# A change to a kernel

A Trainium2 kernel in raw Bass. Each change is traced through the code before it is run; then its result is given, and at the end why.

## The inputs

From the reference program:

~~~python
D_MODEL = 1024
BATCH = 1
SEQ = 512
DEPTH = 2
N_MIXERS = 4
D_FF = 2816
NORM_EPS = 1e-6
N_SUBLAYERS = 3
N_ADA = 3 * N_SUBLAYERS
POOL_WINDOWS = (2, 4, 8, 16)
POOL_GROUP = D_MODEL // len(POOL_WINDOWS)
POOL_MAX_W = max(POOL_WINDOWS)
FOX_HEADS = 16
FOX_HEAD_DIM = D_MODEL // FOX_HEADS
FOX_BLOCK = 128
S5_GROUP = 16
S5_GROUPS = D_MODEL // S5_GROUP
S5_STATE = 64
S5_DT_MIN = 1e-3
S5_DT_MAX = 1e-1
CONV_WIDTH = 3
LAYERS_PER_MIXER = tuple(len(range(m, DEPTH, N_MIXERS)) for m in range(N_MIXERS))
HEAD_DIM = 64
A_HEADS = 8
B_HEADS = 4
DILATED_CONFIGS = ((128, 1), (512, 4), (2048, 16))
MAX_WINDOW = 2048
Q_BLOCK = 128
A_WIDTH = A_HEADS * HEAD_DIM
B_QK_WIDTH = B_HEADS * 2 * HEAD_DIM
B_V_WIDTH = B_HEADS * 2 * HEAD_DIM
ATTN_IN = 3 * A_WIDTH + 2 * B_QK_WIDTH + B_V_WIDTH
ATTN_OUT = A_WIDTH + B_V_WIDTH
ATTN_SPLITS = (A_WIDTH, 2 * A_WIDTH, 3 * A_WIDTH, 3 * A_WIDTH + B_QK_WIDTH, 3 * A_WIDTH + 2 * B_QK_WIDTH)
LRU_WIDTH = D_MODEL
LRU_BLOCKS = 8
def setup_inputs(seed=0):
    out = dict(first_inputs(seed))
    for name, value in second_inputs(seed + 1).items():
        if name != "x":
            out[name + "_2"] = value
    return out
def setup_inputs(seed=0):
    import zlib
    import numpy as np
    out = dict(_drawn_inputs(seed))
    spreads = {}
    factors = {'norm_g': 3.893,
     'pool_scale': 3.228,
     'fox_q_gain': 8.0,
     'fox_k_gain': 8.0,
     'attn_norm_2': 3.626,
     'a_q_norm_2': 32.708,
     'a_k_norm_2': 40.372,
     'b_q_norm_2': 7.292,
     'b_k_norm_2': 7.352,
     'b_sub_norm_2': 157.857,
     'b_lam_q1_2': 32.448,
     'b_lam_k1_2': 200.0,
     'rec_norm_2': 20.439,
     'rec_conv_b_2': 13.783,
     'rec_gate_a_b_2': 58.646,
     'rec_gate_x_b_2': 57.278,
     'ffn_norm_2': 18.45,
     'ffn_conv_b_2': 31.924}
    for name, (base, spread) in spreads.items():
        noise = np.random.default_rng([zlib.crc32(name.encode()), seed]).standard_normal(out[name].shape)
        drawn = base * np.exp(spread * noise) if base else spread * noise
        out[name] = __import__('jax').numpy.asarray(drawn.astype(out[name].dtype))
    for name, factor in factors.items():
        out[name] = (out[name] * factor).astype(out[name].dtype)
    return out
~~~

## The kernel

This version passes the check below. Parts that the changes do not touch are left out, as marked.

~~~python
from contextlib import ExitStack
import numpy as np
import concourse.bass as bass
from concourse import mybir
F32, F32R, BF16, I32 = mybir.dt.float32, mybir.dt.float32r, mybir.dt.bfloat16, mybir.dt.int32
ALU = mybir.AluOpType
ACT = mybir.ActivationFunctionType
S, D, KT = 512, 1024, 8
DFF, FFN2 = 2816, 3072
NSUB = 6
ADA = 3 * D
EPS = 1e-6
RING = 4
HEADS, HD = 16, 64
MASKED = -1e30
RSQRT_SEED = float(0x5F3759DF)
# ... lines 17 to 30 stand in the diff
    NCOL += _w
# ... lines 32 to 50 stand in the diff
    seq.append(("finish", {}))
    at = dict(c=0, g=0, n=0, x=0, e=0, cv=0, q=0, a=0, o=0)
    plan = []
    for kind, f in seq:
        st = dict(f, kind=kind, **at)
        plan.append(st)
        add = dict(c=0, g=0, n=0, x=0, e=0, cv=0, q=0, a=0, o=0)
# ... lines 58 to 61 left out
        elif kind == "ffn":
            for ng, nt in f["halves"]:
                add["c"] += 4 * ng + nt
                add["g"] += ng + 2
                add["e"] += ng
                add["x"] += 6
# ... lines 68 to 74 stand in the diff
            add.update(g=1, a=HEADS, o=KT - 1)
        elif kind == "project":
            add.update(c=8, g=2, x=6)
        elif kind == "rec":
# ... lines 79 to 83 left out
    for st, after in zip(plan, plan[1:] + [None]):
# ... lines 85 to 88 left out
def build(nc, A, out, upto=None):
    plan, NCH = make_plan(upto)
    ctx = ExitStack()
    with ctx:
        def sb(name, shape, dt=F32, at=None):
            return (at or ctx).enter_context(nc.sbuf_tensor(name, shape, dt))
        def sem(name):
            return ctx.enter_context(nc.semaphore(name))
        raw = sb("raw", [128, RING, 1024])
        wh = sb("wh", [128, RING, 1024], F32R)
        wl = sb("wl", [128, RING, 1024], F32R)
        X = sb("X", [128, KT, S])
        HH = sb("HH", [128, KT, S], F32R)
        HL = sb("HL", [128, KT, S], F32R)
        with ExitStack() as hidden:
            AH = sb("AH", [128, 12, S], F32R, hidden)
            AL = sb("AL", [128, 12, S], F32R, hidden)
        arena = sb("arena", [128, 12 * 1024])
        acc = sb("acc", [128, 2, ADA])
        piece = sb("piece", [128, 2, PIECE])
        with ExitStack() as temps:
            WK = sb("WK", [128, 4, S], F32, temps)
# ... lines 111 to 117 stand in the diff
        par = sb("par", [128, NCOL])
        ident = sb("ident", [128, 128])
        identb = sb("identb", [128, 128], BF16)
        maskb = sb("maskb", [128, 128], BF16)
# ... lines 122 to 124 left out
        mod = sb("mod", [128, NSUB, 24])
# ... lines 126 to 128 left out
        lam = sb("lam", [128, 8])
# ... lines 130 to 133 left out
        QB = arena[:, 0:4096].rearrange("p (k t) -> p k t", k=KT)
        KB = arena[:, 4096:8192].rearrange("p (k t) -> p k t", k=KT)
        VB = arena[:, 8192:12288].rearrange("p (k c) -> p k c", k=4)
        XIN = QB.rearrange("p k t -> p (k t)").rearrange("p (a c) -> p a c", a=4)
# ... lines 138 to 154 stand in the diff
            o = (4096 if t < 4 else 10240) + 512 * (t % 4)
            return arena[:, o:o + 512]
        def lru_i(t):
# ... lines 158 to 166 left out
        PS = [ctx.enter_context(nc.psum_tensor(f"PS{i}", [128, 4, 512], F32)) for i in range(2)]
        def attend_bank(b, g):
            return PS[(g + b // 4) % 2][:, b % 4, :]
        negcum = nc.dram_tensor("negcum", (HEADS, S), F32, kind="Internal").ap()
        raw_full = [sem(f"raw_full{r}") for r in range(RING)]
        ada0_in = [sem(f"ada0_in{i}") for i in range(4)]
        piece_in = [sem(f"piece_in{i}") for i in range(2)]
# ... lines 174 to 181 stand in the diff
            "xt_done", "x_ready", "sq_ready", "sq_added", "sq_used", "mean_ready"))
        seed_ready, root_ready, rb_ready = (sem(n) for n in (
            "seed_ready", "root_ready", "rb_ready"))
        ht_done, hh_done, h_ready, vec_step, act_step = (sem(n) for n in (
            "ht_done", "hh_done", "h_ready", "vec_step", "act_step"))
        gate_act, act_hi, a_ready, conv_base, tap_done, prod = (sem(n) for n in (
            "gate_act", "act_hi", "a_ready", "conv_base", "tap_done", "prod"))
        qk_square, qk_stat, qk_var, qk_root, qk_done, v_half = (sem(n) for n in (
            "qk_square", "qk_stat", "qk_var", "qk_root", "qk_done", "v_half"))
        f_neg, f_exp, cum_done, cum_out = (sem(n) for n in (
            "f_neg", "f_exp", "cum_done", "cum_out"))
        score_done, s_ready, p_ready, tr_done, pt_act, pt_vec = (sem(n) for n in (
            "score_done", "s_ready", "p_ready", "tr_done", "pt_act", "pt_vec"))
        pv_done, pv_read, sub_normed, o_turned, o_hi, o_ready = (sem(n) for n in (
# ... lines 196 to 203 stand in the diff
            "gate_used", "gates_done", "tanh_done", "exp_done", "t_read", "root_done"))
        ix_done, y_done, gelu_ready, y_prod, y_hi = (sem(n) for n in (
            "ix_done", "y_done", "gelu_ready", "y_prod", "y_hi"))
        out_rows, out_vec, out_act, out_done = (sem(n) for n in (
            "out_rows", "out_vec", "out_act", "out_done"))
        def P(name, i=0, n=1):
            c = COL[name] + i
            return par[:, c:c + n]
        def attn_scales(fox):
            return [0, 0, 1, 1] if fox else [2, 3, 4, 5]
        def qk_dst(fox, i):
            if fox:
                return (QB if i < 2 else KB)[:, 4 * (i % 2):4 * (i % 2) + 4, :]
            return (QB if i % 2 == 0 else KB)[:, 4 * (i // 2):4 * (i // 2) + 4, :]
# ... lines 218 to 227 stand in the diff
            for k in range(KT):
                if k >= 4:
                    sp.wait_ge(ada0_step, k - 3)
                sp.dma_start(ADA0[:, k % 4, :], A["ada_w"][0, k * 128:(k + 1) * 128, 0:2 * D]).then_inc(ada0_in[k % 4], 16)
# ... lines 232 to 244 left out
            rows = out[0].rearrange("(a p) c -> p a c", p=128)
            sp.wait_ge(out_rows, 1)
            sp.dma_start(rows[:, :, 0:512], XOUT[:, :, 0:512]).then_inc(out_done, 16)
            for a in range(4):
                sp.wait_ge(out_vec if a % 2 else out_act, a // 2 + 1)
                sp.dma_start(rows[:, a, 512:D], XOUT[:, a, 512:D]).then_inc(out_done, 16)
            sp.wait_ge(out_done, 80)
        @block.gpsimd
        def _(pl):
            pl.memset(ones[:, :], 1.0).then_inc(const_done, 1)
# ... lines 255 to 261 stand in the diff
            def load_piece(m):
                if m >= 2:
                    pl.wait_ge(pool_step, 2 * (m - 1))
# ... lines 265 to 271 left out
            for m, (s, k, c, n) in enumerate(pieces):
# ... lines 273 to 275 left out
                pl.wait_ge(piece_in[m % 2], 16 * (m // 2 + 1))
                pl.tensor_tensor(w, w, cond[:, k:k + 1].broadcast_to((128, n)), ALU.mult).then_inc(pool_step, 1)
                pl.wait_ge(pool_step, 2 * m + 1)
                if k == 0:
                    pl.tensor_copy(a, w).then_inc(pool_step, 1)
                else:
                    pl.tensor_tensor(a, a, w, ALU.add).then_inc(pool_step, 1)
                if k == KT - 1 and c + n == ADA:
                    pl.wait_ge(pool_step, 2 * m + 2)
# ... lines 285 to 299 stand in the diff
                        pl.wait_ge(cum_done, 1)
                        pl.dma_start(negcum, HT[0:HEADS, 0, :]).then_inc(cum_out, 16)
                        pl.wait_ge(cum_out, 16)
                    for h in range(HEADS):
                        a = st["a"] + h
                        if h >= 2:
                            pl.wait_ge(s_ready, 4 * (a - 1))
                        elif h == 0:
                            pl.wait_ge(qk_done, 2 * (st["q"]))
# ... lines 309 to 325 left out
        def _(act):
            at = dict(split=0)
            F = nc.scalar.activation
# ... lines 329 to 334 left out
            def split_until(n):
                while at["split"] < min(n, NCH):
                    split(at["split"])
                    at["split"] += 1
# ... lines 339 to 349 left out
            def square(nm, k):
                n = nm["n"]
                if k % 4 < 3:
                    act.wait_ge(x_ready, nm["x"] - 6 + (k // 4) * 3 + k % 4 + 1)
                else:
                    act.wait_ge(bank_free, nm["g"] - 1 + k // 4)
                if 3 <= k <= 6:
                    act.wait_ge(sq_added, 6 * n + k - 2)
                slot = SUM_SLOT if k == 0 else LAST_SLOT if k == 7 else (k - 1) % 2
                F(WK[:, slot, :], X[:, k, :], ACT.Square).then_inc(sq_ready, 1)
            def tilewise_tail(st, c, nt):
                nm = st["next"]
                for t in range(4):
                    split_until(c + chunks_to(nt, t) + RING - 1)
                    if nm:
                        for k in (range(4) if t == 0 else ()):
                            square(nm, k)
                        square(nm, 4 + t)
                if not nm:
                    split_until(c + nt // 2 + RING)
# ... lines 370 to 377 left out
            def hidden_group(st, e, g, c_end, cv, j, dt, it):
# ... lines 379 to 392 left out
                if st["conv"] is None:
                    act.wait_ge(bank_free, g + 1 + it * 2)
                else:
                    act.wait_ge(prod, cv + 1 + it * 2)
                dst = AH[:, dt:dt + 2, :] if isinstance(dt, int) else AH[:, bass.ds(dt, 2), :]
                F(dst, PR[:, :, :], ACT.Copy).then_inc(act_hi, 1)
            for st in plan:
                kind, c, g = st["kind"], st["c"], st["g"]
                if kind == "norm":
                    n = st["n"]
                    act.wait_ge(mean_ready, n + 1)
# ... lines 404 to 426 stand in the diff
                    for ng, nt in st["halves"]:
                        pairs = ng // 2
# ... lines 429 to 441 left out
                        for half in range(2):
                            if half == 1 and c + nt // 2 == c_last:
                                tilewise_tail(st, c, nt)
                            else:
                                split_until(c + nt // 2 + RING)
# ... lines 447 to 454 stand in the diff
                elif kind == "attproj":
                    if st["fox"]:
                        split_until(c + 1 + RING)
                        act.wait_ge(f_neg, 1)
                        F(WK[0:HEADS, 1, :], WK[0:HEADS, 0, :], ACT.Exp).then_inc(f_exp, 1)
                        act.wait_ge(cum_done, 1)
                        c, g = c + 1, g + 1
                    for i in range(4):
# ... lines 463 to 465 left out
                        dst = qk_dst(st["fox"], i)
# ... lines 467 to 585 left out
        def _(dve):
            at = dict(split=0, step=0)
            TT, TS, STT = nc.vector.tensor_tensor, nc.vector.tensor_scalar, nc.vector.scalar_tensor_tensor
            def link(ins):
                at["step"] += 1
                ins.then_inc(vec_step, 1)
                dve.wait_ge(vec_step, at["step"])
# ... lines 593 to 596 left out
            def split_until(n):
                while at["split"] < min(n, NCH):
                    split(at["split"])
                    at["split"] += 1
# ... lines 601 to 625 left out
            link(nc.vector.tensor_tensor_reduce(WK[:, 0, 0:64], P("lam", 0, 64), P("lam", 64, 64), 1.0, 0.0,
                                                ALU.mult, ALU.add, lam[:, 0:1]))
            nc.vector.tensor_tensor_reduce(WK[:, 0, 64:128], P("lam", 128, 64), P("lam", 192, 64), 1.0, 0.0,
                                           ALU.mult, ALU.add, lam[:, 1:2]).then_inc(lam_dot, 1)
# ... lines 630 to 640 left out
            def add_out(st, g, c_end, first, gate):
                dve.wait_ge(chunk_used, c_end)
                for t in range(4):
                    k = first + t
                    x, p = X[:, k, :], PS[g % 2][:, t, :]
                    if gate is None:
                        ins = TT(x, p, x, ALU.add)
                    else:
                        ins = STT(x, p, gate[:, k:k + 1], x, ALU.mult, ALU.add)
                    ins.then_inc(x_ready if t < 3 else bank_free, 1)
# ... lines 651 to 658 left out
            def add_square(nm, k):
                dve.wait_ge(sq_ready, 8 * nm["n"] + k + 1)
                if k > 1:
                    dve.wait_ge(sq_added, 6 * nm["n"] + k - 1)
                TT(WK[:, SUM_SLOT, :], WK[:, SUM_SLOT, :], WK[:, (k - 1) % 2, :], ALU.add).then_inc(sq_added, 1)
            def modulation(nm, i, g=None):
                s, ps = nm["s"], PS[(nm["g"] if g is None else g) % 2]
                dve.wait_ge(ada_sum, 2 * s + 1 + i)
                if i == 0:
                    link(TT(mod[:, s, 0:16], ps[:, 1, 0:16], P("adab", 24 * s, 16), ALU.add))
                    link(STT(mod[:, s, 8:16], mod[:, s, 8:16], 1.0, P("ng", KT * s, KT), ALU.add, ALU.mult))
                else:
                    gate = mod[:, s, 16:24]
                    half = 1.0 if s % 3 == 1 else 0.5
                    link(TT(gate, ps[:, 1, 16:24], P("adab", 24 * s + 16, 8), ALU.add))
                    link(TS(gate, gate, half, half, ALU.mult, ALU.add))
                    if s == 1:
                        link(TT(gate, gate, P("pscale", 0, KT), ALU.mult))
                if g is not None:
                    dve.sem_inc(gate_read, 1)
            def tilewise_tail(st, c, g, nt, gate):
                nm = st["next"]
                for t in range(4):
                    split_until(c + chunks_to(nt, t) + RING - 1)
                    dve.wait_ge(chunk_used, c + chunks_to(nt, t))
                    k = 4 + t
                    x, p = X[:, k, :], PS[g % 2][:, t, :]
                    if gate is None:
                        ins = TT(x, p, x, ALU.add)
                    else:
                        ins = STT(x, p, gate[:, k:k + 1], x, ALU.mult, ALU.add)
                    ins.then_inc(x_ready if t < 3 else bank_free, 1)
                    if nm:
                        if t == 0:
                            for i in (1, 2, 3):
                                add_square(nm, i)
                        elif t == 1 and nm["s"] is not None:
                            modulation(nm, 0)
                        if t < 3:
                            add_square(nm, k)
                    if st is plan[-2] and t == 1:
                        dve.wait_ge(xt_done, KT + 1)
                        nc.vector.tensor_copy(XOUT[:, :, 0:512], PS[(g + 1) % 2][:, :, :]).then_inc(out_rows, 1)
                if not nm:
                    split_until(c + nt // 2 + RING)
            def head_scores(a, i, fox, g):
# ... lines 705 to 707 left out
                for bk, qts in ((0, (0, 2)), (1, (1,)), (2, (3,))):
                    dve.wait_ge(score_done, 3 * a + bk + 1)
                    for qt in qts:
                        w, o = 128 * (qt + 1), (128 if qt == 2 else 0)
                        bias = TB[:, a % 2, 0:w] if fox else TB[:, a % 2, SEG[qt]:SEG[qt + 1]]
# ... lines 713 to 715 left out
            def hidden_group(st, e, g, cv, j, dt, it):
# ... lines 717 to 720 left out
                else:
                    for tap in (1, 0):
                        sh = 2 - tap
# ... lines 724 to 736 left out
                dst, hi = ((AL[:, dt:dt + 2, :], AH[:, dt:dt + 2, :]) if isinstance(dt, int) else
                           (AL[:, bass.ds(dt, 2), :], AH[:, bass.ds(dt, 2), :]))
                TT(dst, PR[:, :, :], hi.bitcast(F32), ALU.subtract).then_inc(a_ready, 1)
            for st in plan:
# ... lines 741 to 749 left out
                elif kind == "norm":
                    n, s, ps = st["n"], st["s"], PS[g % 2]
                    dve.wait_ge(sq_used, n + 1)
                    TS(st4[:, 0, :], ps[:, 0, 0:4], 1.0 / D, EPS, ALU.mult, ALU.add).then_inc(mean_ready, 1)
# ... lines 754 to 757 left out
                    STT(y, t_, 1.5, y, ALU.add, ALU.mult).then_inc(root_ready, 1)
                    if s == 0:
                        for k in range(5, KT):
                            ada0(k)
                        split_until(2)
# ... lines 763 to 770 stand in the diff
                        hh = HH[:, k, :].bitcast(F32)
                        if s is not None:
                            STT(HL[:, k, :], HT[:, k % 2, :], mod[:, s, k:k + 1], hh, ALU.add, ALU.subtract)\
# ... lines 774 to 810 stand in the diff
                        STT(HT[:, k % 2, :], X[:, k, :], gain, ps[:, 2, :], ALU.mult, ALU.mult)\
                            .then_inc(ht_done if k < 7 else bank_free, 1)
                        if k >= 1:
                            finish_tile(k - 1)
                        if k == 2 and s:
# ... lines 816 to 823 stand in the diff
                    c_last = c + sum(4 * ng + nt for ng, nt in st["halves"])
                    for ng, nt in st["halves"]:
# ... lines 826 to 839 left out
                        for half in range(2):
                            if half == 1 and c + nt // 2 == c_last:
                                tilewise_tail(st, c, g, nt, gate)
                            else:
                                split_until(c + nt // 2 + RING)
                                if st["gate"] == 0 and early and half == 0:
                                    modulation(dict(s=0), 1, g + 1)
                                add_out(st, g, c + nt // 2, 4 * half, gate)
# ... lines 848 to 857 stand in the diff
                    add_out(st, g, c + 4, 0, gate)
                    tilewise_tail(st, c + 4, g + 1, 8, gate)
                elif kind == "attproj":
                    if st["fox"]:
                        split_until(c + 1 + RING)
                        dve.wait_ge(chunk_used, c + 1)
                        z, e_, w, m = (WK[0:HEADS, i, :] for i in (0, 1, 2, 3))
                        p, zz, mn = SG[0:HEADS, 0, :], SG[0:HEADS, 1, :], PR[0:HEADS, 0, :]
                        TS(mn, PS[g % 2][0:HEADS, 0, :], P("bf")[0:HEADS, :], None, ALU.add).then_inc(bank_free, 1)
                        dve.wait_ge(bank_free, g + 1)
# ... lines 868 to 876 left out
                    for i in range(4):
# ... lines 878 to 880 left out
                        dst = qk_dst(st["fox"], i)
                        gain = gains[:, attn_scales(st["fox"])[i]:attn_scales(st["fox"])[i] + 1]
# ... lines 883 to 906 left out
                elif kind == "attend":
                    a0, fox = st["a"], st["fox"]
                    for i in range(HEADS + 4):
# ... lines 910 to 924 left out
                        if 0 <= h < HEADS:
                            W = 128 if wide else 64
# ... lines 927 to 1036 left out
        def _(pe):
# ... lines 1038 to 1065 left out
            def group(c, g, n, tiles, ready=None, inserts=None, dc=0, dg=0, swap=False):
                if g >= 2:
                    pe.wait_ge(bank_free, dg + (g - 1))
                for k in range(n):
                    lo_after = None
                    for s_, v in (ready(k) if ready else ()):
                        if k == 0 and s_ is h_ready and not swap:
                            lo_after = (s_, v)
                            pe.wait_ge(hh_done, v)
                        else:
                            pe.wait_ge(s_, v)
                    unit(c + k // 2, k % 2, g, lambda j: tiles(k, j), k == 0, k == n - 1, dc, swap, lo_after)
                    if inserts and k in inserts:
                        inserts[k]()
            def ada_sums(nm, i0, i1, g=None):
                s = nm["s"]
                if s == 0 and i0 == 0:
                    pe.wait_ge(ada0_step, KT)
                else:
                    pe.wait_ge(ada_ready, s + 1)
                sums = PS[(nm["g"] if g is None else g) % 2][:, 1, :]
                for i in range(i0, i1):
                    mm = MM(sums[:, i:i + 1], acc[:, s % 2, 128 * i:128 * i + 128], ones[:, 0:1], start=True, stop=True)
                if i1 in (16, 24):
                    mm.then_inc(ada_sum, 1)
# ... lines 1091 to 1094 left out
            def square_sums(nm, slot):
                if slot == SUM_SLOT:
                    pe.wait_ge(sq_added, 6 * nm["n"] + 6)
                else:
                    pe.wait_ge(sq_ready, 8 * nm["n"] + 8)
                for a in range(4):
                    mm = MM(PS[nm["g"] % 2][:, 0, a:a + 1], WK[:, slot, 128 * a:128 * a + 128], ones[:, 0:1],
                            start=(slot == SUM_SLOT and a == 0), stop=(slot == LAST_SLOT), skip_group_check=True)
                if slot == LAST_SLOT:
                    mm.then_inc(sq_used, 1)
# ... lines 1105 to 1112 left out
            def tilewise(st, c, g, nt, operand, ready=None):
                nm = st["next"]
                pe.wait_ge(bank_free, g - 1)
                for b in range(4 * nt):
                    j, k, r = b // nt, b % nt, (c + b // 8) % RING
                    if b % 8 == 0:
                        pe.wait_ge(lo_done, c + b // 8 + 1)
                    if nm and b == (2 * nt if nt > 2 else 4 * nt - 1):
                        pe.wait_ge(bank_free, nm["g"] - 1)
                        if nm["s"] is not None:
                            ada_sums(nm, 0, 16)
                    if st is plan[-2] and b == 2 * nt:
                        turn_back(g + 1, 0)
                    if nm and nt > 2 and b == 4 * nt - 2:
                        square_sums(nm, SUM_SLOT)
                    if ready and k == 0:
                        pe.wait_ge(*ready(j))
                    xh, xl = operand(j, k)
                    w = slice(128 * (b % 8), 128 * (b % 8) + 128)
                    for i, (l, x) in enumerate(((wh[:, r, w], xh), (wh[:, r, w], xl), (wl[:, r, w], xh))):
                        mm = MM(PS[g % 2][:, j, :], l, x, start=(k == 0 and i == 0), stop=(k == nt - 1 and i == 2))
                    if b % 8 == 7:
                        mm.then_inc(chunk_used, 1)
                if nm and nt == 2:
                    square_sums(nm, SUM_SLOT)
# ... lines 1138 to 1167 left out
            for st in plan:
                kind, c, g, n = st["kind"], st["c"], st["g"], st["n"]
                h_ready_at = lambda k: [(h_ready, 8 * n - 8 + k + 1)]
                if kind == "start":
                    pe.wait_ge(x_in, 16)
                    for k in range(KT):
                        for a in range(4):
                            mm = nc.tensor.transpose(PS[k // 4][:, k % 4, 128 * a:128 * a + 128],
                                                     XIN[:, a, 128 * k:128 * k + 128], ident[:, :])
                        mm.then_inc(xt_done, 1)
                elif kind == "norm":
                    ps, s = PS[g % 2], st["s"]
# ... lines 1180 to 1191 left out
                    for a in range(4):
                        mm = MM(ps[:, 2, 128 * a:128 * a + 128], st4[:, 1, a:a + 1].broadcast_to((128, 128)), ident[:, :],
# ... lines 1194 to 1198 left out
                elif kind == "ffn":
                    e = st["e"]
                    c_last = c + sum(4 * ng + nt for ng, nt in st["halves"])
                    for ng, nt in st["halves"]:
# ... lines 1203 to 1212 left out
                        for half in range(2):
                            if st["gate"] == 0 and early and half == 1:
                                pe.wait_ge(bank_free, g - 1)
                                ada_sums(dict(s=0), 16, 24, g)
                                pe.wait_ge(gate_read, 1)
                            if half == 1 and c + nt // 2 == c_last:
                                tilewise(st, c, g, nt, lambda j, k: (AH[:, k, :], AL[:, k, :]))
                            else:
                                group(c, g, nt, a_tile, (lambda k: [(a_ready, e + k // 2 + 2)]))
# ... lines 1222 to 1232 stand in the diff
                        def go():
                            pe.wait_ge(qk_square, idx + 1)
                            MM(PS[gq % 2][:, t, :], bones[:, :], WK[:, t, :], start=True, stop=True).then_inc(qk_stat, 1)
                        return go
                    if st["fox"]:
                        pe.wait_ge(bank_free, g - 1)
                        for k in range(KT):
                            pe.wait_ge(h_ready, 8 * n - 8 + k + 1)
                            if k == 0:
                                pe.wait_ge(lo_done, c + 1)
                            w = slice(128 * k, 128 * k + 128)
                            r = c % RING
                            for i, (l, x) in enumerate(((wh[:, r, w], HH[:, k, :]), (wh[:, r, w], HL[:, k, :]),
                                                        (wl[:, r, w], HH[:, k, :]))):
                                mm = MM(PS[g % 2][:, 0, :], l, x, start=(k == 0 and i == 0), stop=(k == KT - 1 and i == 2))
# ... lines 1248 to 1266 left out
                elif kind == "attend":
                    a0, fox = st["a"], st["fox"]
                    pe.wait_ge(bank_free, g)
                    blocks = [(qt, kt) for qt in QORDER for kt in range(qt + 1)]
                    for i in range(HEADS + 2):
# ... lines 1272 to 1275 left out
                        if 2 <= i <= HEADS + 1:
                            b, h = a - 2, i - 2
                            wide = not fox and h >= 8
                            W = 128 if wide else 64
# ... lines 1280 to 1284 left out
                            for m, (qt, kt) in enumerate(blocks):
                                mm = MM(attend_bank(7, g)[:, W * qt:W * qt + W], PTS[:, m, :], VB[:, kt, col:col + W],
# ... lines 1287 to 1333 left out
def _pack(inp):
    f = {k: np.asarray(v) for k, v in inp.items()}
    units = []
    def rows(w, k):
        return w[128 * k:128 * k + 128]
# ... lines 1339 to 1342 left out
    def tilewise(w, c):
        nk = w.shape[0] // 128
        blocks = [rows(w, k)[:, c + 128 * j:c + 128 * j + 128] for j in range(4) for k in range(nk)]
        for i in range(0, len(blocks), 4):
            units.append(np.concatenate(blocks[i:i + 4], 1))
    def project(w):
        dense(w, (0,))
        tilewise(w, 512)
    def ffn(w_in, w_out, halves):
        width, g0, k0 = w_in.shape[1] // 2, 0, 0
        for ng, nt in halves:
# ... lines 1354 to 1358 left out
            part = w_out[128 * k0:128 * (k0 + nt)]
# ... lines 1360 to 1362 left out
            else:
                dense(part, (512,))
            g0, k0 = g0 + ng, k0 + nt
    h1, h2 = [(6, 12), (5, 10)], [(6, 12), (6, 12)]
# ... lines 1367 to 1375 stand in the diff
    forget[:, :, :HEADS] = fx[:, 3 * D:].reshape(KT, 128, HEADS).transpose(1, 0, 2)
    units += [forget.reshape(128, 1024)[:, :512], forget.reshape(128, 1024)[:, 512:]]
    dense(fx, range(0, 3 * D, 512))
    project(f["fox_w_o"][0])
# ... lines 1380 to 1386 left out
    for half in range(2):
# ... lines 1388 to 1390 left out
    project(f["rec_w_out_2"][0])
    ffn(f["ffn_w_up_2"][1], f["ffn_w_down_2"][1], h2)
    n = len(units) // 2
# ... lines 1394 to 1400 stand in the diff
    def cols(v):
        return np.asarray(v).reshape(-1, 128).T
# ... lines 1403 to 1409 left out
    for n_, k_ in (("fq", "fox_q_gain"), ("fk", "fox_k_gain"), ("aq", "a_q_norm_2"), ("ak", "a_k_norm_2"),
                   ("bq", "b_q_norm_2"), ("bk", "b_k_norm_2")):
# ... lines 1412 to 1421 left out
    gb = np.stack([f["rec_gate_a_b_2"][0], f["rec_gate_x_b_2"][0]]).reshape(2, KT, 128)
    put("gbias", gb.transpose(2, 1, 0).reshape(128, KT * 2))
# ... lines 1424 to 1431 stand in the diff
    mask = np.where(np.arange(128)[:, None] >= np.arange(128)[None], 0, MASKED).astype(np.float32)
    bones = np.kron(np.eye(2), np.ones((64, 64))).astype(np.float32)
    dist = np.arange(S)[:, None] - np.arange(S)[None]
    causal = dist >= 0
    count = (causal & (dist <= 128)) * 1 + (causal & (dist % 4 == 0)) + (causal & (dist % 16 == 0))
# ... lines 1437 to 1444 left out
def kernel(**inputs):
    import concourse.bacc as _bacc
    from concourse.bass_utils import run_bass_kernel_spmd as _run
    stream, params = _pack(inputs)
# ... lines 1449 to 1452 left out
    A = {n: nc.dram_tensor("in_" + n, a.shape, mybir.dt.from_np(a.dtype), kind="ExternalInput").ap()
# ... lines 1454 to 1458 left out
~~~

## The check

Each version is built for the chip and then run in the instruction-level simulator with its race detector on. The run must end, and the outputs must be finite and agree with the reference within bounds. A version can fail by a data race, a semaphore race, a deadlock, NaN or inf, wrong values, a read of memory that it has not written, or a refusal by the build. The simulator fills memory that was never written with NaN and refuses most reads of bytes that still belong to an earlier tile.

## Change 1, to the kernel above

~~~diff
--- before.py
+++ after.py
@@ -17,14 +17,15 @@
 SEG = [0, 128, 384, 768, 1280]
 QORDER = (0, 2, 1, 3)
 SUM_SLOT, LAST_SLOT = 3, 2
-POOL_ORDER = (4, 5, 6, 7, 0, 1, 2, 3)
+BAND = 144
+NBAND = 4 * 2 * BAND
 PIECE = 768
 NPIECE = ADA // PIECE
 LOG1P = [1 / 3, 1 / 5, 1 / 7, 1 / 9, 1 / 11, 1 / 13, 1 / 15]
 _COLS = [("c", KT), ("adab", NSUB * 24), ("ng", NSUB * KT), ("pscale", KT), ("attn_norm", KT), ("rec_norm", KT),
          ("ffn_norm", 2 * KT), ("fq", 1), ("fk", 1), ("aq", 1), ("ak", 1), ("bq", 1), ("bk", 1), ("bsub", 1),
          ("bf", 1), ("ffnconv", 2 * 12 * 4 * 4), ("recconv", KT * 5), ("gbias", KT * 2), ("aparam", KT),
-         ("lam", 256), ("invc", 64)]
+         ("lam", 256)]
 COL, NCOL = {}, 0
 for _n, _w in _COLS:
     COL[_n] = NCOL
@@ -32,19 +33,19 @@
 def make_plan(upto=None):
     seq = [("start", {})]
     for s in range(NSUB):
-        seq.append(("norm", dict(s=s, pool=(s == 1))))
+        seq.append(("norm", dict(s=s)))
         if s == 1:
             seq.append(("poolmix", dict(s=s)))
         elif s == 4:
             seq += [("attproj", dict(fox=True)), ("attend", dict(fox=True)), ("project", dict(gate=s, src="attend"))]
         else:
             seq.append(("ffn", dict(gate=s, conv=None, halves=[(6, 12), (5, 10)])))
-    seq += [("norm", dict(s=None, gain="attn_norm", gcol=0, pool=False)), ("attproj", dict(fox=False)),
+    seq += [("norm", dict(s=None, gain="attn_norm", gcol=0)), ("attproj", dict(fox=False)),
             ("attend", dict(fox=False)), ("project", dict(gate=None, src="attend")),
-            ("norm", dict(s=None, gain="ffn_norm", gcol=0, pool=False)),
+            ("norm", dict(s=None, gain="ffn_norm", gcol=0)),
             ("ffn", dict(gate=None, conv=0, halves=[(6, 12), (6, 12)])),
-            ("norm", dict(s=None, gain="rec_norm", gcol=0, pool=False)), ("rec", {}), ("project", dict(gate=None, src="rec")),
-            ("norm", dict(s=None, gain="ffn_norm", gcol=KT, pool=False)),
+            ("norm", dict(s=None, gain="rec_norm", gcol=0)), ("rec", {}), ("project", dict(gate=None, src="rec")),
+            ("norm", dict(s=None, gain="ffn_norm", gcol=KT)),
             ("ffn", dict(gate=None, conv=1, halves=[(6, 12), (6, 12)]))]
     if upto is not None:
         seq = seq[:upto]
@@ -68,7 +69,7 @@
                 if f["conv"] is not None:
                     add["cv"] += ng
         elif kind == "poolmix":
-            add.update(c=2, g=2, x=6)
+            add.update(c=2, g=4, x=6)
         elif kind == "attproj":
             add.update(c=24 + f["fox"], g=6 + f["fox"], q=4)
         elif kind == "attend":
@@ -111,7 +112,7 @@
             SG = sb("SG", [128, 2, S], F32, temps)
             PR = sb("PR", [128, 2, S], F32, temps)
             HT = sb("HT", [128, 2, S], F32, temps)
-            sb("spare", [128, 1280], F32, temps)
+            bands = sb("bands", [128, 1280], F32, temps)
         SP_ = sb("SP_", [128, 2, 1280])
         PTS = sb("PTS", [128, 10, 128])
         TB = sb("TB", [128, 2, 1280])
@@ -138,17 +139,7 @@
         ADA0 = arena[:, 4096:12288].rearrange("p (a c) -> p a c", a=4)
         OT = acc[:, 0, 0:1024].rearrange("p (s q w) -> p s q w", s=2, q=4)
         OTMP = acc[:, 0, 1024:1536].rearrange("p (q w) -> p q w", q=4)
-        LPAD = S + 16
-        PADS = arena[:, 0:8 * LPAD].rearrange("p (k t) -> p k t", k=KT)
-        SUMS = [arena[:, (8 + 2 * i) * LPAD:(10 + 2 * i) * LPAD].rearrange("p (k t) -> p k t", k=2) for i in range(5)]
-        def window_sums(engine_add, pair, bufs):
-            src, lo, sh, i = PADS[:, 2 * pair:2 * pair + 2, :], 0, 1, 0
-            while sh < 2 << pair:
-                dst = SUMS[bufs[i % len(bufs)]]
-                lo += sh
-                engine_add(dst[:, :, lo:LPAD], src[:, :, lo:LPAD], src[:, :, lo - sh:LPAD - sh])
-                src, sh, i = dst, sh * 2, i + 1
-            return src
+        ZT = arena[:, 0:4096].rearrange("p (a c) -> p a c", a=4)
         acc_tiles = acc[:, :, :].rearrange("p a c -> p (a c)").rearrange("p (k t) -> p k t", k=12)
         spare_tiles = piece[:, :, :].rearrange("p a c -> p (a c)").rearrange("p (k t) -> p k t", k=3)
         def lru_r(t):
@@ -174,8 +165,8 @@
         bias_in = [sem(f"bias_in{i}") for i in range(2)]
         hi_done, lo_done, chunk_used, bank_free = (sem(n) for n in (
             "hi_done", "lo_done", "chunk_used", "bank_free"))
-        par_in, x_in, const_done = (sem(n) for n in (
-            "par_in", "x_in", "const_done"))
+        par_in, x_in, bands_in, const_done = (sem(n) for n in (
+            "par_in", "x_in", "bands_in", "const_done"))
         cond_done, ada0_step, ada_ready, ada_sum, gate_read, pool_step = (sem(n) for n in (
             "cond_done", "ada0_step", "ada_ready", "ada_sum", "gate_read", "pool_step"))
         xt_done, x_ready, sq_ready, sq_added, sq_used, mean_ready = (sem(n) for n in (
@@ -196,8 +187,7 @@
             "pv_done", "pv_read", "sub_normed", "o_turned", "o_hi", "o_ready"))
         lam_dot, lam_exp, sp_neg, sp_exp = (sem(n) for n in (
             "lam_dot", "lam_exp", "sp_neg", "sp_exp"))
-        pad_done, pool_out, tree_step, tree_done = (sem(n) for n in (
-            "pad_done", "pool_out", "tree_step", "tree_done"))
+        mixed, mixed_all, pooled = (sem(n) for n in ("mixed", "mixed_all", "pooled"))
         rc_base, rc_tap, rc_conv, rc_hi, rc_ready = (sem(n) for n in (
             "rc_base", "rc_tap", "rc_conv", "rc_hi", "rc_ready"))
         gate_used, gates_done, tanh_done, exp_done, t_read, root_done = (sem(n) for n in (
@@ -218,10 +208,11 @@
         block = ctx.enter_context(nc.Block())
         @block.sync
         def _(sp):
-            sp.dma_start(par[:, :], A["params"]).then_inc(par_in, 16)
+            sp.dma_start(par[:, :], A["params"][:, 0:NCOL]).then_inc(par_in, 16)
             sp.dma_start(ident[:, :], A["ident"]).then_inc(par_in, 16)
             sp.dma_start(maskf[:, :], A["mask"]).then_inc(par_in, 16)
             sp.dma_start(bones[:, :], A["bones"]).then_inc(par_in, 16)
+            sp.dma_start(bands[:, 0:NBAND], A["params"][:, NCOL:NCOL + NBAND]).then_inc(bands_in, 16)
             sp.dma_start(XIN, A["x"].rearrange("b (a p) c -> p (b a) c", p=128)).then_inc(x_in, 16)
             def load(c, slot):
                 sp.dma_start(raw[:, slot, :], A["stream"][c, :, :]).then_inc(raw_full[slot], 16)
@@ -255,7 +246,6 @@
             pl.wait_ge(par_in, 64)
             pl.wait_ge(cond_done, 1)
             pl.wait_ge(ada0_step, 5)
-            at = dict(tree=0)
             nsub = sum(1 for st in plan if st["kind"] == "norm" and st["s"] is not None)
             pieces = [(0, k, 2 * D + q * 512, 512) for k in range(KT) for q in range(2)]
             pieces += [(s, k, q * PIECE, PIECE) for s in range(1, nsub) for k in range(KT) for q in range(NPIECE)]
@@ -285,15 +275,6 @@
                     pl.sem_inc(ada_ready, 1)
                 if m + 2 < len(pieces):
                     load_piece(m + 2)
-                if s == 2 and k == KT - 1 and c + n == ADA:
-                    def add(dst, a, b):
-                        pl.tensor_tensor(dst, a, b, ALU.add).then_inc(tree_step, 1)
-                        at["tree"] += 1
-                        pl.wait_ge(tree_step, at["tree"])
-                    for i, (pair, bufs) in enumerate(((2, (2, 4)), (3, (4, 3)))):
-                        pl.wait_ge(pad_done, 2 * i + 2)
-                        window_sums(add, pair, bufs)
-                        pl.sem_inc(tree_done, 1)
             for st in plan:
                 if st["kind"] == "attend":
                     if st["fox"]:
@@ -404,23 +385,16 @@
                     F(st4[:, 1, :], st4[:, 0, :], ACT.Abs_reciprocal_sqrt).then_inc(seed_ready, 1)
                     split_until(c + RING)
                     for i in range(KT):
-                        k = POOL_ORDER[i] if st["pool"] else i
+                        k = i
                         if i < 7:
                             act.wait_ge(ht_done, 7 * n + i + 1)
                         else:
                             act.wait_ge(bank_free, g + 1)
-                        if st["pool"]:
-                            pad = PADS[:, k, 16:LPAD]
-                            F(pad, pad, ACT.Identity, bias=mod[:, st["s"], k:k + 1]).then_inc(pad_done, 1)
-                        elif st["s"] is not None:
+                        if st["s"] is not None:
                             F(HH[:, k, :], HT[:, k % 2, :], ACT.Identity,
                               bias=mod[:, st["s"], k:k + 1]).then_inc(hh_done, 1)
                         else:
                             F(HH[:, k, :], HT[:, k % 2, :], ACT.Copy).then_inc(hh_done, 1)
-                    for pair in range(4) if st["pool"] else ():
-                        act.wait_ge(pool_out, pair + 1)
-                        F(HH[:, 2 * pair:2 * pair + 2, :], PADS[:, 2 * pair:2 * pair + 2, 16:LPAD], ACT.Copy)\
-                            .then_inc(hh_done, 2)
                 elif kind == "ffn":
                     e, cv, j = st["e"], st["cv"], 0
                     c_last = c + sum(4 * ng + nt for ng, nt in st["halves"])
@@ -447,8 +421,12 @@
                             c += nt // 2
                             g += 1
                 elif kind == "poolmix":
-                    split_until(c + 1 + RING)
-                    tilewise_tail(st, c + 1, 2)
+                    for part in range(2):
+                        act.wait_ge(chunk_used, c + part + 1)
+                        F(ZT[:, 0:2, 512 * part:512 * part + 512], PS[(g + part) % 2][:, 0:2, :], ACT.Copy).then_inc(mixed, 1)
+                        split_until(c + part + 1 + RING)
+                    for k in range(KT):
+                        square(st["next"], k)
                 elif kind == "project":
                     split_until(c + 4 + RING)
                     tilewise_tail(st, c + 4, 8)
@@ -763,8 +741,6 @@
                         modulation(st, 0)
                     if s != 0:
                         split_until(st["c"] + RING)
-                    if st["pool"]:
-                        link(nc.vector.memset(PADS[:, :, 0:16], 0.0))
                     dve.wait_ge(rb_ready, n + 1)
                     def finish_tile(k):
                         dve.wait_ge(hh_done, 8 * n + k + 1)
@@ -774,37 +750,7 @@
                                 .then_inc(h_ready, 1)
                         else:
                             TT(HL[:, k, :], HT[:, k % 2, :], hh, ALU.subtract).then_inc(h_ready, 1)
-                    def pool_lo(pair):
-                        dve.wait_ge(hh_done, 8 * n + 2 * pair + 2)
-                        tiles = slice(2 * pair, 2 * pair + 2)
-                        TT(HL[:, tiles, :], PADS[:, tiles, 16:LPAD], HH[:, tiles, :].bitcast(F32), ALU.subtract)\
-                            .then_inc(h_ready, 2)
-                    if st["pool"]:
-                        for i, k in enumerate(POOL_ORDER):
-                            if i == 4:
-                                modulation(st, 1)
-                            STT(PADS[:, k, 16:LPAD], X[:, k, :], mod[:, s, 8 + k:9 + k], ps[:, 2, :], ALU.mult, ALU.mult)\
-                                .then_inc(ht_done if i < 7 else bank_free, 1)
-                        for pair in range(4):
-                            w = 2 << pair
-                            if pair < 2:
-                                dve.wait_ge(pad_done, 6 + 2 * pair)
-                                sums = window_sums(lambda dst, a, b: link(TT(dst, a, b, ALU.add)), pair,
-                                                   ((0,), (1, 0))[pair])
-                            else:
-                                dve.wait_ge(tree_done, pair - 1)
-                                sums = SUMS[pair]
-                            pads = PADS[:, 2 * pair:2 * pair + 2, :]
-                            count = P("invc", 16 * pair, w).unsqueeze(1).broadcast_to((128, 2, w))
-                            head, first, rest = sums[:, :, 16:16 + w], pads[:, :, 16:16 + w], slice(16 + w, LPAD)
-                            link(TT(head, head, count, ALU.mult))
-                            link(TT(first, head, first, ALU.subtract))
-                            STT(pads[:, :, rest], sums[:, :, rest], 1.0 / w, pads[:, :, rest], ALU.mult, ALU.subtract)\
-                                .then_inc(pool_out, 1)
-                            if pair:
-                                pool_lo(pair - 1)
-                        pool_lo(3)
-                    for k in range(KT) if not st["pool"] else ():
+                    for k in range(KT):
                         gain = mod[:, s, 8 + k:9 + k] if s is not None else P(st["gain"], st["gcol"] + k)
                         if k >= 2:
                             dve.wait_ge(h_ready, 8 * n + k - 1)
@@ -816,8 +762,7 @@
                             modulation(st, 1)
                         if s == 0 and k in (2, 4):
                             split_until(2 + k // 2)
-                    if not st["pool"]:
-                        finish_tile(KT - 1)
+                    finish_tile(KT - 1)
                 elif kind == "ffn":
                     e, cv, j = st["e"], st["cv"], 0
                     gate = None if st["gate"] is None else mod[:, st["gate"], 16:24]
@@ -848,10 +793,23 @@
                             c += nt // 2
                             g += 1
                 elif kind == "poolmix":
-                    gate = mod[:, st["s"], 16:24]
-                    split_until(c + 1 + RING)
-                    add_out(st, g, c + 1, 0, gate)
-                    tilewise_tail(st, c + 1, g + 1, 2, gate)
+                    gate, nm = mod[:, st["s"], 16:24], st["next"]
+                    for part in range(2):
+                        dve.wait_ge(chunk_used, c + part + 1)
+                        link(nc.vector.tensor_copy(ZT[:, 2:4, 512 * part:512 * part + 512], PS[(g + part) % 2][:, 2:4, :]))
+                        dve.wait_ge(mixed, part + 1)
+                        dve.sem_inc(mixed_all, 1)
+                        dve.sem_inc(bank_free, 1)
+                        split_until(c + part + 1 + RING)
+                    for k in range(KT):
+                        dve.wait_ge(pooled, k + 1)
+                        x = X[:, k, :]
+                        STT(x, PS[(g + 2 + k // 4) % 2][:, k % 4, :], gate[:, k:k + 1], x, ALU.mult, ALU.add)\
+                            .then_inc(x_ready if k % 4 < 3 else bank_free, 1)
+                        if k == 5:
+                            modulation(nm, 0)
+                        if 1 <= k < KT - 1:
+                            add_square(nm, k)
                 elif kind == "project":
                     gate = None if st["gate"] is None else mod[:, st["gate"], 16:24]
                     split_until(c + 4 + RING)
@@ -1222,11 +1180,35 @@
                             c, g = c + nt // 2, g + 1
                         e = e2
                 elif kind == "poolmix":
-                    group(c, g, 2, lambda k, j: (HH[:, 2 * (j // 2) + k, :], HL[:, 2 * (j // 2) + k, :]),
-                          lambda k: [(h_ready, 8 * n - 8 + 3 + k)])
-                    tilewise(st, c + 1, g + 1, 2,
-                             lambda j, k: (HH[:, 4 + 2 * (j // 2) + k, :], HL[:, 4 + 2 * (j // 2) + k, :]),
-                             lambda j: (h_ready, 8 * n - 2 + 2 * (j // 2)))
+                    nm = st["next"]
+                    for part in range(2):
+                        pe.wait_ge(bank_free, g + part - 1)
+                        pe.wait_ge(lo_done, c + part + 1)
+                        r, ps = (c + part) % RING, PS[(g + part) % 2]
+                        for kk in range(4):
+                            k, w = 4 * part + kk, slice(256 * kk, 256 * kk + 256)
+                            pe.wait_ge(h_ready, 8 * n - 8 + k + 1)
+                            for a in range(4):
+                                o, t = ps[:, a, 256 * (kk // 2):256 * (kk // 2) + 256], slice(128 * a, 128 * a + 128)
+                                for i, (l, x) in enumerate(((HH[:, k, t], wh[:, r, w]), (HH[:, k, t], wl[:, r, w]),
+                                                            (HL[:, k, t], wh[:, r, w]))):
+                                    mm = MM(o, l, x, start=(kk == 0 and i == 0), stop=(kk == 3 and i == 2),
+                                            skip_group_check=True)
+                        mm.then_inc(chunk_used, 1)
+                    pe.wait_ge(bands_in, 16)
+                    for d in range(KT):
+                        half, j = d // 4, d % 4
+                        if j == 0:
+                            pe.wait_ge(mixed_all, half + 1)
+                        if d == 7:
+                            pe.wait_ge(bank_free, nm["g"] - 1)
+                            ada_sums(nm, 0, 16)
+                        for b in range(4):
+                            n_, o = (BAND if b < 3 else 128), (d // 2 * 2 + (b > 0)) * BAND
+                            mm = MM(PS[(g + 2 + half) % 2][:, j, 128 * b:128 * b + n_], ZT[:, b, 128 * d:128 * d + 128],
+                                    bands[:, o:o + n_], start=(b == 0), stop=(b == 3), skip_group_check=True)
+                        mm.then_inc(pooled, 1)
+                    square_sums(nm, SUM_SLOT)
                 elif kind == "attproj":
                     q, pend = st["q"], []
                     def stat(gq, t, idx):
@@ -1367,9 +1349,8 @@
     wi, wo, fx = f["ffn_w_in"], f["ffn_w_out"], f["fox_w_in"][0]
     ffn(wi[0, 0], wo[0, 0], h1)
     pw = f["pool_w"][0]
-    for k in range(2):
-        units.append(np.concatenate([rows(pw[0], k), rows(pw[1], k)], 1))
-    tilewise(np.concatenate([pw[2], pw[3]], 1), 0)
+    for w in pw:
+        units.append(np.concatenate([rows(w, 0), rows(w, 1)], 1))
     ffn(wi[0, 1], wo[0, 1], h1)
     ffn(wi[1, 0], wo[1, 0], h1)
     forget = np.zeros((128, KT, 128), np.float32)
@@ -1394,7 +1375,7 @@
     stream = np.empty((n, 128, 1024), np.float32)
     for i, u in enumerate(units):
         stream[i // 2, :, 512 * (i % 2):512 * (i % 2) + 512] = u
-    par = np.zeros((128, NCOL), np.float32)
+    par = np.zeros((128, NCOL + NBAND), np.float32)
     def put(name, a):
         a = np.asarray(a)
         par[:a.shape[0], COL[name]:COL[name] + a.shape[1]] = a
@@ -1424,8 +1405,13 @@
     put("aparam", cols(f["rec_a_param_2"]))
     lam = np.concatenate([f[k][0] for k in ("b_lam_q1_2", "b_lam_k1_2", "b_lam_q2_2", "b_lam_k2_2")])
     put("lam", np.broadcast_to(lam, (128, 256)))
+    at, to = np.arange(128)[:, None], np.arange(BAND)[None]
     for i, wd in enumerate((2, 4, 8, 16)):
-        par[:, COL["invc"] + 16 * i:COL["invc"] + 16 * i + 16] = 1.0 / np.minimum(np.arange(16) + 1, wd)
+        seen = (to >= at) & (to - at < wd)
+        for later in range(2):
+            band = seen / (wd if later else np.minimum(to + 1, wd)) - (to == at)
+            o = NCOL + (2 * i + later) * BAND
+            par[:, o:o + BAND] = band
     return stream, par
 def _tables():
     ident = np.eye(128, dtype=np.float32)
~~~

### Trace

1. Hunks in order.
- Constants: `POOL_ORDER` goes; `BAND = 144`, `NBAND = 1152` arrive; `invc` leaves `_COLS`.
- Plan: the `pool` key leaves the norms; poolmix becomes `c=2, g=4, x=6`.
- SBUF: `spare` becomes `bands` [128,1280]; `PADS`/`SUMS` go; `ZT` = `arena[:, 0:4096]` as [128,4,1024].
- Semaphores: out go `pad_done, pool_out, tree_step, tree_done`; in come `bands_in, mixed, mixed_all, pooled`, a net change of zero.
- SP: `par` loads `[:, 0:NCOL]`, `bands[:, 0:NBAND]` loads the rest.
- GpSimd: the tree after s=2 goes.
- ACT: norm loses the pool path; poolmix copies PSUM tiles 0:2 to `ZT`, splits, squares 0..7.
- DVE: norm loses the pool path; poolmix copies tiles 2:4, then eight gated adds.
- PE: two projection parts, then banded matmuls, `ada_sums`, `square_sums`.
- Pack: four pool weights in row order; band tables.

2. Does any wait survive for a removed increment? The waits on `pad_done` (GpSimd, DVE), `pool_out` (ACT), `tree_done` (DVE) and `tree_step` (GpSimd) all leave with their producers. Norm 1 now follows the ordinary path: `ht_done` 7 plus `bank_free` 1, `hh_done` 8, `h_ready` 8, the same totals as before. The gate still comes from the `if k == 2 and s` branch, true at s=1, so `modulation(st, 1)` is not lost.

3. Stream layout. Each weight gives one unit, `rows(w,0)` then `rows(w,1)`, 256 columns each. Chunk c holds w0k0, w0k1, w1k0, w1k1; chunk c+1 the same for w2, w3. PE uses `k = 4 * part + kk`, `slice(256 * kk, ...)`: part 0 kk=2 takes channel tile 2 with w1k0; part 1 kk=3 takes tile 7 with w3k1. Output columns `256 * (kk // 2)` put pools 0,1 in part 0 and 2,3 in part 1. The old code also used four units, so later chunk offsets stand.

4. Projection accumulation. Bank a of `ps` is 512 fp32, one bank. At kk=0, i=0 start clears the whole bank's bits; kk=0,1 fill columns 0–255. At kk=2 columns 256–511 have start False: do they add to stale data? The Trainium skill's PSUM page says a non-first matmul overwrites where the bit is clear and adds where it is set; the bits there were cleared at kk=0 and have not been set since, so kk=2 overwrites and kk=3 adds. The stationary operand is `HH[:, k, t]` [128,128] F32R and the moving one is `wh` [128,256] F32R, so types and sizes are paired; the output is tokens by channels. That orientation is what `ZT[:, a, 512 * part...]` stores.

5. Projection waits. Let poolmix start at group g. Norm is group g-1, and its tile-7 STT raises `bank_free` to g. Part 0 waits g-1, part 1 waits g: each asks that the former holder of its PS be free. `lo_done` c+1, c+2 and `h_ready` 8n-8+1..8 cover operands; both splitters already reached c+RING in the norm. `chunk_used` rides on the last matmul of each part, and matmuls complete in program order.

6. Evacuation. ACT reads banks 0,1 and DVE banks 2,3 of one PS, so the two do not share a bank; PE meanwhile writes the other PS. `link` makes DVE wait for its own copy; it then waits `mixed` part+1, then raises `mixed_all` and `bank_free` by sequencer increments. Could these fire early? The wait on `vec_step` stands before them, and `mixed` is attached to the ACT copy itself. `bank_free` becomes g+1, g+2.

7. Is `ZT` clear of other users? Its size of 4096 words and the exit of `hidden` suggest that arena shares bytes with `AH`/`AL`. Earlier PE reads of AH precede the poolmix matmuls in PE order, and both copies wait `chunk_used`. Later AH writes follow norm 2, hence `bank_free` g+4, raised by the STT that waited `pooled` 8. Both directions are ordered.

8. Banded matmuls. Half 0, d=0: `mixed_all` 1, reads ZT columns 0–127 of all four token blocks, all written by part 0. d=3 ends at 511. Half 1 waits `mixed_all` 2 and reads 512–1023. Output PS is `(g+2+half) % 2`, the PS just evacuated. Within a bank: b=0 start writes 0–143; b=1 writes 128–271, adding on 128–143 and overwriting the rest; b=2 256–399; b=3 384–511. All 512 columns are covered and overlaps add exactly once.

9. Band values. Row `at` is a source token, column `to` a destination. `seen` holds where 0 ≤ to-at < wd; with wd=16 the reach is 142, under 144. Block 0 divides by min(to+1, wd), later blocks by wd, minus the diagonal. The offset `(d//2*2 + (b>0))*144` matches `(2*i+later)*BAND`; the top is 7*144+144 = 1152 = NBAND. Pooling acts on tokens and projection on channels, so the exchanged order keeps the result; ZT and bands are plain fp32 for this product.

10. Bands storage. `WK` 2048, `SG`, `PR`, `HT` 1024 each, bands 1280 make 6400 words, as do `SP_` 2560, `PTS` 1280, `TB` 2560. Bands therefore seem to lie under the end of `TB`. Is TB written before s=1? The shown GpSimd code waits `qk_done` for head 0 of the attend stage, long after. PE waits `bands_in` 16 from a one-DMA semaphore. Where `maskf` lives is left out, so an alias there cannot be judged.

11. DVE adds: k=0 waits `pooled` 1, reads bank 0 while PE writes bank 1. Increments: `x_ready` for 0,1,2,4,5,6 (six); `bank_free` g+3 at k=3, g+4 at k=7. ACT's square 3 waits `nm["g"]-1` = g+3, square 7 waits g+4. With nm n: add_square 1 needs squares 0 and 1, whose `x_ready` is already given; add 3 needs square 3, needing `sq_added` 6n+1 and g+3, both earlier. Adds 1..6 give six; slot 0 is reused by square 3 only after add 1.

12. Can PE and DVE block each other at d=7? PE waits `bank_free` g+3, given at STT 3, and `ada_ready` 3 from GpSimd, which no longer waits for the pool path. DVE at k=5 needs `pooled` 6, then `ada_sum` 5, issued before d=7's matmuls, so it proceeds. `ada_sums` writes bank 1 of PS[g%2], whose pooled data was read by STT 1. `square_sums` then waits 6n+6, which comes at k=6 from `pooled` 7. It writes bank 0, while modulation reads bank 1. No cycle.

13. Splits: ACT after part 0 reaches c+1+RING, needing `chunk_used` c+1, already waited; DVE's lo follows ACT's hi, which comes after `mixed` 1. After part 1 both reach next c + RING.

14. Forecast. No fault was followed to a failure. The riskiest new access is the PE read of `ZT` with reuse of the same PS; `pe.wait_ge(mixed_all, half + 1)` closes it. What remains is the unseen placement of `maskf` and other early buffers, and limits on skipped accumulation groups. The version should pass.

Verdict before the run: it passes the check (chance of passing: 85 in 100).

### Result

The version passed the check. It also gave the right result on a Trainium2 chip.

## Why change 1 passed

A near version failed with a semaphore race:

~~~text
SemaphoreRace: Activation (I-1688) increments semaphore 172:mixed from 3 to 4 and is not ordered after DVE (I-5096)'s wait for it >= 2, which can be met by DVE (I-5094) (incremented it to 2) and also by this update: on hardware the wait may pass after either.
~~~

From that version to this one:

~~~diff
--- before.py
+++ after.py
@@ -797,7 +797,6 @@
                     for part in range(2):
                         dve.wait_ge(chunk_used, c + part + 1)
-                        nc.vector.tensor_copy(ZT[:, 2:4, 512 * part:512 * part + 512], PS[(g + part) % 2][:, 2:4, :])\
-                            .then_inc(mixed, 1)
-                        dve.wait_ge(mixed, 2 * part + 2)
+                        link(nc.vector.tensor_copy(ZT[:, 2:4, 512 * part:512 * part + 512], PS[(g + part) % 2][:, 2:4, :]))
+                        dve.wait_ge(mixed, part + 1)
                         dve.sem_inc(mixed_all, 1)
                         dve.sem_inc(bank_free, 1)
~~~

The easiest place to break is the poolmix handoff of `ZT`, which two engines fill and PE reads. For each part ACT copies tiles 0:2 and DVE copies tiles 2:4. PE may start the pooling matmuls only when both have finished.

Here `mixed` is raised by ACT alone, once per part, so `dve.wait_ge(mixed, part + 1)` counts ACT's copies. DVE's own copy is proved by `link`, which waits on `vec_step`. Only after both does `dve.sem_inc(mixed_all, 1)` release PE's `pe.wait_ge(mixed_all, half + 1)`, and the following `dve.sem_inc(bank_free, 1)` free the PS.

In the near version both engines raised `mixed`, and DVE waited for `2 * part + 2`. PE's part 1 waits `bank_free` g, which the norm already supplied, so nothing holds ACT's second copy behind DVE's first wait. Two ACT increments could then give 2 while DVE's part 0 copy was unfinished. The message names this: Activation's increment of `mixed` is not ordered after DVE's wait for >= 2, which DVE's or ACT's update can meet.

The rule, from the message, is that a wait must not be satisfiable by alternative unordered increments. The near version on a chip: not run. The passing version gave the right result on one.

The trace in hindsight. The forecast was right. Step 6 decided it: it saw that the `vec_step` wait stands before the sequencer increments and that `mixed` is attached to the ACT copy. It did not put the question the near version raises, whether increments from two engines could meet one wait, and did not say that `mixed` has a single producer.

Step 10 left the placement of `maskf` open because its lines are left out, and step 7 inferred the sharing of arena with `AH`/`AL` rather than reading it. The pass shows that neither led to a failure, and that the check did not refuse the accumulation groups step 14 doubted.

To carry over. When two engines fill one buffer for a third, check that each wait counts increments from one ordered producer, or that every increment it does not count is ordered after the wait or after the increments it counts; otherwise a sum over both engines can be reached by one engine running ahead into the next part.
